# A change to a kernel

A Trainium2 kernel in Tile. Each change is traced through the code before it is run; then its result is given, and at the end why.

## The inputs

From the reference program:

~~~python
D_MODEL = 1024
BATCH = 1
SEQ = 1024
DEPTH = 2
CHUNK = 64
Q_BLOCK = 128
N_MIXERS = 2
ATTN_HEADS = 8
ATTN_HEAD_DIM = D_MODEL // (2 * ATTN_HEADS)
ATTN_V_DIM = 2 * ATTN_HEAD_DIM
ROPE_THETA = 10000.0
LAMBDA_STD = 0.1
D_RNN = D_MODEL
RG_BLOCK = 256
RG_HEADS = D_RNN // RG_BLOCK
CONV_WIDTH = 4
RG_C = 8.0
D_FF = 4 * D_MODEL
NORM_EPS = 1e-6
SUBLN_EPS = 1e-5
kernel_name = "hybrid_diffattn_rglru_streaming"
_first_inputs = setup_inputs
_narrow_inputs = setup_inputs
~~~

The reference program's inputs, by name, type and shape:

~~~text
x: float32 [1, 1024, 1024]
mix_norm_g: float32 [2, 1024]
mlp_norm_g: float32 [2, 1024]
attn_w_qkv: float32 [1, 1024, 3072]
attn_w_o: float32 [1, 1024, 1024]
attn_lq1: float32 [1, 64]
attn_lk1: float32 [1, 64]
attn_lq2: float32 [1, 64]
attn_lk2: float32 [1, 64]
attn_subln_g: float32 [1, 128]
rec_w_x: float32 [1, 1024, 1024]
rec_w_y: float32 [1, 1024, 1024]
rec_conv_w: float32 [1, 4, 1024]
rec_conv_b: float32 [1, 1024]
rec_w_a: float32 [1, 4, 256, 256]
rec_b_a: float32 [1, 1024]
rec_w_i: float32 [1, 4, 256, 256]
rec_b_i: float32 [1, 1024]
rec_lambda: float32 [1, 1024]
rec_w_o: float32 [1, 1024, 1024]
mlp_w1: float32 [2, 1024, 4096]
mlp_w2: float32 [2, 4096, 1024]
final_norm_g: float32 [1024]
~~~

## The kernel

This version passes the check below. Lines that stand in the diff are not repeated here, as marked.

~~~python
import math
from contextlib import ExitStack
import numpy as np
import concourse.bass as bass
import concourse.tile as tile
from concourse import mybir
from concourse.masks import make_identity
F32 = mybir.dt.float32
F32R = mybir.dt.float32r
AF = mybir.ActivationFunctionType
ALU = mybir.AluOpType
AX = mybir.AxisListType
P = 128
D = 1024
S = 1024
NK = D // P
NT = S // P
H = 8
HD = 64
DFF = 4096
CH = 512
EPS = 1e-6
SUBLN_EPS = 1e-5
LAMBDA_INIT = 0.8 - 0.6 * math.exp(-0.3 * 0)
NEG = -3.0e38
def rope_tables():
    inv = np.float32(1.0) / np.power(10000.0, np.arange(0, HD, 2) / HD).astype(np.float32)
    ang = np.arange(S, dtype=np.float32)[:, None] * inv[None, :]
    cos = np.cos(ang.astype(np.float64)).astype(np.float32).T
    sin = np.sin(ang.astype(np.float64)).astype(np.float32).T
    c = np.concatenate([cos, cos, cos, cos], axis=0)
    s = np.concatenate([-sin, sin, -sin, sin], axis=0)
    return np.ascontiguousarray(c), np.ascontiguousarray(s)
class Trunk:
    def __init__(self, ctx, tc, ins, out):
        self.tc, self.nc, self.ins, self.out = tc, tc.nc, ins, out
# ... lines 37 to 45 stand in the diff
    def raw(self, src, shape):
        t = self.t4("raw", F32, shape, "R")
        self.nc.sync.dma_start(out=t, in_=src)
# ... lines 49 to 65 stand in the diff
        mm = self.nc.tensor.matmul
        mm(out, lh, rh, start=start, stop=False)
        mm(out, lh, rl, start=False, stop=False)
# ... lines 69 to 75 stand in the diff
        make_identity(nc, self.ident)
        self.ones = c.tile([P, 1], F32, name="ones")
# ... lines 78 to 104 stand in the diff
        for i, n in enumerate(("attn_lq1", "attn_lk1", "attn_lq2", "attn_lk2")):
            nc.sync.dma_start(out=l4[:, i, :], in_=ins[n].to_broadcast([P, HD]))
        pr = self.t4("lpr", F32, (P, 2, HD))
        nc.vector.tensor_tensor(out=pr, in0=l4[:, 0::2, :], in1=l4[:, 1::2, :], op=ALU.mult)
        sm = self.sm("lsum", 2, 1)
        nc.vector.tensor_reduce(out=sm, in_=pr, axis=AX.X, op=ALU.add)
        base = self.sm("lbase", 2, 1)
        nc.vector.memset(base, math.e)
        ex = self.sm("lexp", 2, 1)
        nc.gpsimd.tensor_tensor(out=ex, in0=base, in1=sm, op=ALU.pow)
        self.neglam = self.const.tile([P, 1], F32, name="neglam")
        nc.vector.scalar_tensor_tensor(out=self.neglam, in0=ex[:, 1:2], scalar=LAMBDA_INIT, in1=ex[:, 0:1],
                                       op0=ALU.subtract, op1=ALU.subtract)
    def rsqrt_small(self, src, scale, eps, w):
        nc = self.nc
        ms = self.sm("ms", w)
        nc.vector.tensor_scalar(out=ms, in0=src, scalar1=scale, scalar2=eps, op0=ALU.mult, op1=ALU.add)
# ... lines 122 to 150 stand in the diff
        nc.vector.scalar_tensor_tensor(out=lo, in0=src, scalar=col, in1=hi.bitcast(F32), op0=ALU.mult, op1=ALU.subtract)
    def norm_begin(self):
        self.new_xg = [None] * NK
        self.ssacc = None
    def norm_block(self, k, x, gname, g0):
        nc = self.nc
        hi, lo = self.t4("xgh", F32R), self.t4("xgl", F32R)
        self.scaled_split(x, self.vec(gname, g0 + k), hi, lo)
        self.new_xg[k] = (hi, lo)
        if self.ssacc is None:
            self.ssacc = self.t4("ssacc")
            nc.scalar.activation(out=self.ssacc, in_=x, func=AF.Square)
        else:
# ... lines 164 to 175 stand in the diff
            for j in range(4):
                t = half * 4 + j
                nc.tensor.matmul(pb[:, j * P : (j + 1) * P], r[:, t : t + 1].to_broadcast([P, P]), self.ident,
# ... lines 179 to 186 stand in the diff
            a, b = wh[:, k, sel], wl[:, k, sel]
            for half in range(2):
                cs = slice(half * CH, (half + 1) * CH)
                mm(ps[:, cs], a, xh[:, cs], start=(k == 0), stop=False)
                mm(ps[:, cs], a, xl[:, cs], start=False, stop=False)
# ... lines 192 to 223 stand in the diff
        for d in range(4):
            s = d ^ 1
            nc.scalar.activation(out=sw[d * 32 : d * 32 + 32], in_=ps[s * 32 : s * 32 + 32], func=AF.Copy, scale=scale)
        q = self.t4(name)
        nc.vector.scalar_tensor_tensor(out=q, in0=ps, scalar=scale, in1=self.cos, op0=ALU.mult, op1=ALU.mult)
# ... lines 229 to 268 stand in the diff
            j1 = min(i + 1, j0 + 4)
# ... lines 270 to 317 stand in the diff
        for half in range(2):
            xt = [self.raw(x[t * P : (t + 1) * P, :], (P, D)) for t in range(half * 4, half * 4 + 4)]
            for k in range(NK):
                ps = self.acc1()
# ... lines 322 to 340 stand in the diff
        nc.vector.scalar_tensor_tensor(out=u, in0=ps, scalar=0.0, in1=rb, op0=ALU.max, op1=ALU.mult)
        hh, hl = self.t4("hh", F32R), self.t4("hl", F32R)
        nc.scalar.activation(out=hh, in_=u, func=AF.Square)
        nc.gpsimd.tensor_tensor(out=u, in0=u, in1=u, op=ALU.mult)
        nc.vector.tensor_tensor(out=hl, in0=u, in1=hh.bitcast(F32), op=ALU.subtract)
        return hh, hl
# ... lines 347 to 400 stand in the diff
        nc.vector.tensor_tensor(out=na, in0=lam, in1=neg, op=ALU.min)
        base = self.sm("rc_b", 8, 1)
        nc.vector.memset(base, math.e)
        e = self.sm("rc_e", 8, 1)
        nc.gpsimd.tensor_tensor(out=e, in0=base, in1=na, op=ALU.pow)
        d = self.sm("rc_d", 8, 1)
        nc.vector.tensor_scalar(out=d, in0=e, scalar1=2.0, scalar2=None, op0=ALU.add)
        nc.vector.reciprocal(out=d, in_=d)
        z = self.sm("rc_z", 8, 1)
        nc.vector.tensor_tensor(out=z, in0=e, in1=d, op=ALU.mult)
        z2 = self.sm("rc_z2", 8, 1)
        nc.vector.tensor_tensor(out=z2, in0=z, in1=z, op=ALU.mult)
        s = self.sm("rc_s", 8, 1)
        nc.vector.tensor_scalar(out=s, in0=z2, scalar1=1.0 / 21, scalar2=None, op0=ALU.mult)
        for m in range(19, 1, -2):
            nc.vector.scalar_tensor_tensor(out=s, in0=s, scalar=1.0 / m, in1=z2, op0=ALU.add, op1=ALU.mult)
        nc.vector.scalar_tensor_tensor(out=s, in0=s, scalar=1.0, in1=z, op0=ALU.add, op1=ALU.mult)
        mx = self.sm("rc_m", 8, 1)
# ... lines 419 to 508 stand in the diff
            self.norm_block(m, self.x[m], "mix_norm_g", 8)
        self.mlp(0, to_rec, False)
        def to_mlp(m):
            if m == 0:
                self.norm_begin()
# ... lines 514 to 520 stand in the diff
def build(tc, ins, out):
    with ExitStack() as ctx:
        Trunk(ctx, tc, ins, out).run(ctx)
def kernel(**inputs):
    import concourse.bacc as bacc
    from concourse.bass_utils import run_bass_kernel_spmd
    nc = bacc.Bacc("TRN2", target_bir_lowering=False, num_devices=1, dynamic_dma_scratch_size=1024)
    arrays, ins = {}, {}
    for name in _INS:
        a = np.ascontiguousarray(inputs[name])
        arrays[f"in_{name}_dram"] = a
        ins[name] = nc.dram_tensor(f"in_{name}_dram", a.shape, mybir.dt.from_np(a.dtype), kind="ExternalInput").ap()
    out = nc.dram_tensor("out_dram", (1, S, D), F32, kind="ExternalOutput").ap()
    with tile.TileContext(nc) as tc:
        build(tc, ins, out)
    r = run_bass_kernel_spmd(nc, [arrays], core_ids=[0])
    return r.results[0]["out_dram"]
~~~

## The check

Each version is built for the chip and then run in the instruction-level simulator with its race detector on. The run must end, and the outputs must be finite and agree with the reference within bounds. A version can fail by a data race, a semaphore race, a deadlock, NaN or inf, wrong values, a read of memory that it has not written, or a refusal by the build. The simulator fills memory that was never written with NaN and refuses most reads of bytes that still belong to an earlier tile. Tile gives a tile its slot at its first write; tiles of one tag take their slots in the order in which the code first writes them, while other ready work may be reordered; a deadlock over slots is found when the kernel is built.

## Change 1, to the kernel above

~~~diff
--- before.py
+++ after.py
@@ -37,9 +37,11 @@
         self.const = ctx.enter_context(tc.tile_pool(name="const", bufs=1))
         self.big = ctx.enter_context(tc.tile_pool(name="big", bufs=1))
         self.small = ctx.enter_context(tc.tile_pool(name="small", bufs=4))
-        self.ps = ctx.enter_context(tc.tile_pool(name="ps", bufs=3, space=bass.MemoryType.PSUM))
+        self.ps = ctx.enter_context(tc.tile_pool(name="ps", bufs=1, space=bass.MemoryType.PSUM))
         self.ps1 = ctx.enter_context(tc.tile_pool(name="ps1", bufs=2, space=bass.MemoryType.PSUM))
         self.n = 0
+        self.turn = 0
+        self.w_lo = None
     def t4(self, name, dt=F32, shape=(P, 1024), tag="T"):
         self.n += 1
         return self.big.tile(list(shape), dt, tag=tag, name=f"{name}_{self.n}", bufs=BUFS[tag])
@@ -49,17 +51,23 @@
         return t
     def sm(self, name, w, bufs=4):
         return self.small.tile([P, w], F32, tag=name, name=name, bufs=bufs)
-    def acc2(self):
+    def acc2(self, tag=None):
         self.n += 1
-        return self.ps.tile([P, 1024], F32, tag="S", name=f"acc_{self.n}")
+        if tag is None:
+            self.turn += 1
+            tag = "SSG"[self.turn % 3]
+        return self.ps.tile([P, 1024], F32, tag=tag, name=f"acc_{self.n}", bufs={"S": 2, "G": 1}[tag])
     def acc1(self):
         self.n += 1
         return self.ps1.tile([P, 512], F32, tag="B", name=f"acb_{self.n}")
-    def split(self, src, shape, name, lo_eng=None, tag="T"):
+    def split(self, src, shape, name, tag="T", hi_eng=None, lo_eng=None):
         nc = self.nc
         hi = self.t4(name + "h", F32R, shape, tag)
         lo = self.t4(name + "l", F32R, shape, tag)
-        nc.scalar.activation(out=hi, in_=src, func=AF.Copy)
+        if hi_eng is None:
+            nc.scalar.activation(out=hi, in_=src, func=AF.Copy)
+        else:
+            hi_eng.tensor_copy(out=hi, in_=src)
         (lo_eng or nc.vector).tensor_tensor(out=lo, in0=src, in1=hi.bitcast(F32), op=ALU.subtract)
         return hi, lo
     def mm3(self, out, lh, ll, rh, rl, start, stop):
@@ -69,7 +77,7 @@
         mm(out, ll, rh, start=False, stop=stop)
     def w_cols(self, w, c0):
         raw = self.raw(w[:, c0 : c0 + P].rearrange("(k p) m -> p k m", p=P), (P, NK, P))
-        return self.split(raw, (P, NK, P), "w", self.nc.vector, "W")
+        return self.split(raw, (P, NK, P), "w", "W", lo_eng=self.w_lo)
     def setup(self):
         nc, ins, c = self.nc, self.ins, self.const
         self.ident = c.tile([P, P], F32, name="ident")
@@ -78,27 +86,25 @@
         nc.vector.memset(self.ones, 1.0)
         self.mhalf = c.tile([P, NT], F32, name="mhalf")
         nc.vector.memset(self.mhalf, -0.5)
-    def load_columns(self):
+    def load_columns(self, names, part):
         nc, ins, c = self.nc, self.ins, self.const
         rows = self.t4("rows", F32, (P, P))
         at = 0
-        self.col = {}
-        for name, n in (("mix_norm_g", 16), ("mlp_norm_g", 16), ("rec_conv_w", 32), ("rec_conv_b", 8),
-                        ("rec_b_a", 8), ("rec_b_i", 8), ("rec_lambda", 8), ("attn_subln_g", 1)):
-            nc.sync.dma_start(out=rows[at : at + n], in_=ins[name].rearrange("a (k p) -> (a k) p", p=P)
-                              if name != "rec_conv_w" else ins[name].rearrange("o a (k p) -> (o a k) p", p=P))
-            self.col[name] = at
+        for name in names:
+            src = ins[name]
+            src = src.rearrange("o a (k p) -> (o a k) p", p=P) if len(src.shape) == 3 else src.rearrange("a (k p) -> (a k) p", p=P)
+            n = src.shape[0]
+            nc.sync.dma_start(out=rows[at : at + n], in_=src)
+            self.col[name] = (part, at)
             at += n
         ps = self.acc1()
         nc.tensor.transpose(ps[:, :at], rows[:at], self.ident[:at, :at])
-        self.cols = c.tile([P, P], F32, name="cols")
-        nc.vector.tensor_copy(out=self.cols[:, :at], in_=ps[:, :at])
-        self.g08 = c.tile([P, 1], F32, name="g08")
-        nc.vector.tensor_scalar(out=self.g08, in0=self.vec("attn_subln_g", 0), scalar1=1.0 - LAMBDA_INIT,
-                                scalar2=None, op0=ALU.mult)
-    def vec(self, name, k):
-        at = self.col[name] + k
-        return self.cols[:, at : at + 1]
+        cols = c.tile([P, at], F32, name=f"cols{part}")
+        nc.vector.tensor_copy(out=cols, in_=ps[:, :at])
+        self.cols.append(cols)
+    def vec(self, name, k, n=1):
+        part, at = self.col[name]
+        return self.cols[part][:, at + k : at + k + n]
     def lambda_full(self):
         nc, ins = self.nc, self.ins
         l4 = self.t4("l4", F32, (P, 4, HD))
@@ -122,29 +128,19 @@
         r = self.sm("rstd", w)
         nc.gpsimd.tensor_tensor(out=r, in0=ms, in1=self.mhalf[:, :w], op=ALU.pow)
         return r
-    def load_norm_transpose(self):
-        nc, ins = self.nc, self.ins
-        x = ins["x"][0]
-        self.xg = [None] * NK
-        xn = []
-        for t in range(NT):
-            xt = self.t4("xin")
-            nc.scalar.dma_start(out=xt, in_=x[t * P : (t + 1) * P, :])
-            sq = self.t4("xsq")
-            ss = self.sm("ss", 1)
-            nc.scalar.activation(out=sq, in_=xt, func=AF.Square, accum_out=ss)
-            r = self.rsqrt_small(ss, 1.0 / D, EPS, 1)
-            nc.vector.tensor_scalar(out=xt, in0=xt, scalar1=r, scalar2=None, op0=ALU.mult)
-            xn.append(xt)
+    def load_transpose(self, t):
+        nc = self.nc
+        ts = slice(t * P, (t + 1) * P)
+        xt = self.raw(self.ins["x"][0][ts, :], (P, D))
+        ps = self.acc2("S")
         for k in range(NK):
-            self.xg[k] = (self.t4("xgh", F32R), self.t4("xgl", F32R))
-        for half in range(2):
-            cs = slice(half * CH, (half + 1) * CH)
-            for k in range(NK):
-                ps = self.acc1()
-                for j in range(4):
-                    nc.tensor.transpose(ps[:, j * P : (j + 1) * P], xn[half * 4 + j][:, k * P : (k + 1) * P], self.ident)
-                self.scaled_split(ps, self.vec("mix_norm_g", k), self.xg[k][0][:, cs], self.xg[k][1][:, cs])
+            nc.tensor.transpose(ps[:, k * P : (k + 1) * P], xt[:, k * P : (k + 1) * P], self.ident)
+            self.scaled_split(ps[:, k * P : (k + 1) * P], self.vec("mix_norm_g", k), self.xg[k][0][:, ts], self.xg[k][1][:, ts])
+        sq = self.t4("xsq")
+        nc.scalar.activation(out=sq, in_=xt, func=AF.Square, accum_out=self.ss[:, t : t + 1])
+        ms = self.sm("ms", 1)
+        nc.vector.tensor_scalar(out=ms, in0=self.ss[:, t : t + 1], scalar1=1.0 / D, scalar2=EPS, op0=ALU.mult, op1=ALU.add)
+        nc.gpsimd.tensor_tensor(out=self.rs[:, t : t + 1], in0=ms, in1=self.mhalf[:, :1], op=ALU.pow)
     def scaled_split(self, src, col, hi, lo):
         nc = self.nc
         nc.scalar.activation(out=hi, in_=src, func=AF.Copy, scale=col)
@@ -164,12 +160,8 @@
             sq = self.t4("sq")
             nc.scalar.activation(out=sq, in_=x, func=AF.Square)
             nc.vector.tensor_tensor(out=self.ssacc, in0=self.ssacc, in1=sq, op=ALU.add)
-    def norm_end(self):
-        nc = self.nc
-        ps = self.acc1()
-        for j in range(NT):
-            nc.tensor.matmul(ps[:, j : j + 1], self.ssacc[:, j * P : (j + 1) * P], self.ones, start=True, stop=True)
-        r = self.rsqrt_small(ps[:, :NT], 1.0 / D, EPS, NT)
+    def spread(self, r):
+        nc = self.nc
         rb = self.t4("rstdb")
         for half in range(2):
             pb = self.acc1()
@@ -179,8 +171,13 @@
                                  start=True, stop=True)
             nc.scalar.activation(out=rb[:, half * CH : (half + 1) * CH], in_=pb, func=AF.Copy)
         return rb
-    def gemm_block(self, wh, wl, xs, sel):
-        ps = self.acc2()
+    def norm_end(self):
+        nc = self.nc
+        ps = self.acc1()
+        for j in range(NT):
+            nc.tensor.matmul(ps[:, j : j + 1], self.ssacc[:, j * P : (j + 1) * P], self.ones, start=True, stop=True)
+        return self.spread(self.rsqrt_small(ps[:, :NT], 1.0 / D, EPS, NT))
+    def gemm_steps(self, ps, wh, wl, xs, sel):
         n = len(xs)
         mm = self.nc.tensor.matmul
         for k, (xh, xl) in enumerate(xs):
@@ -192,32 +189,52 @@
             for half in range(2):
                 cs = slice(half * CH, (half + 1) * CH)
                 mm(ps[:, cs], b, xh[:, cs], start=False, stop=(k == n - 1))
+            yield
+    def gemm_block(self, wh, wl, xs, sel):
+        ps = self.acc2()
+        for _ in self.gemm_steps(ps, wh, wl, xs, sel):
+            pass
         return ps
     def proj_block(self, w, c0):
         wh, wl = self.w_cols(w, c0)
         return self.gemm_block(wh, wl, self.xg, slice(0, P))
-    def project_v(self):
+    def load_and_project_v(self):
         nc, w = self.nc, self.ins["attn_w_qkv"][0]
-        self.v = [self.t4("v") for _ in range(NT)]
+        self.xg = [(self.t4("xgh", F32R), self.t4("xgl", F32R)) for _ in range(NK)]
+        self.ss = self.const.tile([P, NT], F32, name="ss0")
+        self.rs = self.const.tile([P, NT], F32, name="rs0")
+        self.v = []
         for c in range(2):
             parts = []
+            if c == 0:
+                self.load_transpose(0)
             for k2 in range(NK // 2):
                 raw = self.raw(w[k2 * 256 : (k2 + 1) * 256, 2 * D + c * CH : 2 * D + (c + 1) * CH]
                                .rearrange("(k p) m -> p k m", p=P), (P, 2, CH))
-                parts.append(self.split(raw, (P, 2, CH), "wv", nc.vector))
-            for t2 in range(NT // 2):
-                ps = self.acc2()
-                for tt in range(2):
-                    t = t2 * 2 + tt
-                    ts = slice(t * P, (t + 1) * P)
-                    for k in range(NK):
-                        wh, wl = parts[k // 2]
-                        xh, xl = self.xg[k]
-                        self.mm3(ps[:, tt * CH : (tt + 1) * CH], xh[:, ts], xl[:, ts], wh[:, k % 2, :], wl[:, k % 2, :],
-                                 k == 0, k == NK - 1)
-                for tt in range(2):
-                    nc.scalar.activation(out=self.v[t2 * 2 + tt][:, c * CH : (c + 1) * CH],
-                                         in_=ps[:, tt * CH : (tt + 1) * CH], func=AF.Copy)
+                parts.append(self.split(raw, (P, 2, CH), "wv"))
+            if c == 0:
+                self.load_transpose(1)
+            vt = [self.t4("v", F32, (P, 2, CH)) for _ in range(NT // 2)]
+            for t in range(NT):
+                ts = slice(t * P, (t + 1) * P)
+                ps = self.acc1()
+                for k in range(NK):
+                    wh, wl = parts[k // 2]
+                    xh, xl = self.xg[k]
+                    self.mm3(ps, xh[:, ts], xl[:, ts], wh[:, k % 2, :], wl[:, k % 2, :], k == 0, k == NK - 1)
+                if c == 0 and t + 2 < NT:
+                    self.load_transpose(t + 2)
+                nc.scalar.activation(out=vt[t // 2][:, t % 2, :], in_=ps, func=AF.Copy, scale=self.rs[:, t : t + 1])
+            self.v.append(vt)
+    def load_rope(self):
+        nc = self.nc
+        cos, sin = rope_tables()
+        self.cos, self.sin = self.t4("cos"), self.t4("sin")
+        nc.sync.dma_start(out=self.cos, in_=nc.inline_tensor(cos, name="rope_cos").ap())
+        nc.sync.dma_start(out=self.sin, in_=nc.inline_tensor(sin, name="rope_sin").ap())
+        rb = self.spread(self.rs)
+        nc.vector.tensor_tensor(out=self.cos, in0=self.cos, in1=rb, op=ALU.mult)
+        nc.gpsimd.tensor_tensor(out=self.sin, in0=self.sin, in1=rb, op=ALU.mult)
     def rope(self, ps, scale, name):
         nc = self.nc
         sw = self.t4("sw")
@@ -229,40 +246,69 @@
         nc.gpsimd.tensor_tensor(out=sw, in0=sw, in1=self.sin, op=ALU.mult)
         nc.vector.tensor_tensor(out=q, in0=q, in1=sw, op=ALU.add)
         return q
-    def project_qk(self):
+    def proj_steps(self, h, tag):
         nc, w = self.nc, self.ins["attn_w_qkv"][0]
-        self.q, self.k = [], []
-        for h in range(H):
-            self.q.append(self.rope(self.proj_block(w, h * P), HD ** -0.5, "q"))
-            self.k.append(self.rope(self.proj_block(w, D + h * P), 1.0, "k"))
+        lo, hi = slice(0, HD), slice(HD, P)
+        wq = self.w_cols(w, h * P)
+        ps = self.acc2(tag)
+        yield from self.gemm_steps(ps, *wq, self.xg, slice(0, P))
+        q = self.rope(ps, HD ** -0.5, "q")
+        qs = [self.t4("qs", F32R), self.t4("qs", F32R)]
+        for c in range(2):
+            a, b = (lo, hi) if c == 0 else (hi, lo)
+            nc.vector.tensor_copy(out=qs[c][a], in_=q[a])
+            nc.vector.tensor_tensor(out=qs[c][b], in0=q[a], in1=qs[c][a].bitcast(F32), op=ALU.subtract)
+        wk = self.w_cols(w, D + h * P)
+        ps = self.acc2(tag)
+        yield from self.gemm_steps(ps, *wk, self.xg, slice(0, P))
+        k = self.rope(ps, 1.0, "k")
+        k1 = self.t4("k1", F32R)
+        nc.vector.tensor_copy(out=k1, in_=k)
+        k2 = [self.t4("k2", F32R), self.t4("k2", F32R)]
+        for c in range(2):
+            a, b = (lo, hi) if c == 0 else (hi, lo)
+            nc.vector.tensor_tensor(out=k2[c][a], in0=k[a], in1=k1[a].bitcast(F32), op=ALU.subtract)
+            nc.scalar.activation(out=k2[c][b], in_=k1[a].bitcast(F32), func=AF.Copy)
+        self.qk[h] = (qs, k1, k2)
     def scores(self, h, i):
         nc = self.nc
         n = (i + 1) * P
-        q, k = self.q[h], self.k[h]
+        qs, k1, k2 = self.qk[h]
         sums = self.sm("sums", 2)
         nmax = self.sm("nmax", 2)
-        pt = []
-        for c in range(2):
+        p = [self.t4("p"), self.t4("p")]
+        cols = slice(i * P, (i + 1) * P)
+        def products(c, out):
             rows = slice(c * HD, (c + 1) * HD)
-            ps = self.acc2()
             for c0 in range(0, n, CH):
                 c1 = min(n, c0 + CH)
-                nc.tensor.matmul(ps[:, c0:c1], q[rows, i * P : (i + 1) * P], k[rows, c0:c1], start=True, stop=True)
-            nc.vector.memset(ps[0:64, n - 64 : n], NEG)
-            nc.vector.tensor_reduce(out=nmax[:, c : c + 1], in_=ps[:, :n], axis=AX.X, op=ALU.max, negate=True)
-            p = self.t4("p")
-            nc.scalar.activation(out=p[:, :n], in_=ps[:, :n], func=AF.Exp, bias=nmax[:, c : c + 1],
+                nc.tensor.matmul(out[:, c0:c1], qs[c][:, cols], k2[c][:, c0:c1], start=True, stop=False)
+                nc.tensor.matmul(out[:, c0:c1], qs[c][rows, cols], k1[rows, c0:c1], start=False, stop=True)
+        def exps(c, src):
+            nc.scalar.activation(out=p[c][:, :n], in_=src, func=AF.Exp, bias=nmax[:, c : c + 1],
                                  accum_out=sums[:, c : c + 1])
-            pt.append(p)
-        r = self.sm("rsum", 2)
+        if n <= CH:
+            ps = self.acc2("S").rearrange("p (c n) -> p c n", c=2)
+            for c in range(2):
+                products(c, ps[:, c, :])
+            nc.vector.memset(ps[0:64, :, n - 64 : n], NEG)
+            nc.vector.tensor_reduce(out=nmax, in_=ps[:, :, :n], axis=AX.X, op=ALU.max, negate=True)
+            for c in range(2):
+                exps(c, ps[:, c, :n])
+        else:
+            for c in range(2):
+                ps = self.acc2("S")
+                products(c, ps)
+                nc.vector.memset(ps[0:64, n - 64 : n], NEG)
+                nc.vector.tensor_reduce(out=nmax[:, c : c + 1], in_=ps[:, :n], axis=AX.X, op=ALU.max, negate=True)
+                exps(c, ps[:, :n])
+        r = self.sm("rsum", 2, 8)
         nc.vector.reciprocal(out=r, in_=sums)
-        c2 = self.sm("c2", 1)
-        nc.vector.tensor_tensor(out=c2, in0=r[:, 1:2], in1=self.neglam, op=ALU.mult)
-        p1, p2 = pt
-        nc.scalar.activation(out=p1[:, :n], in_=p1[:, :n], func=AF.Copy, scale=r[:, 0:1])
-        nc.vector.scalar_tensor_tensor(out=p1[:, :n], in0=p2[:, :n], scalar=c2, in1=p1[:, :n], op0=ALU.mult, op1=ALU.add)
-        return p1
-    def weighted(self, h, i, a, o4):
+        f = self.sm("fac", 1)
+        nc.vector.scalar_tensor_tensor(out=f, in0=sums[:, 0:1], scalar=r[:, 1:2], in1=self.neglam, op0=ALU.mult, op1=ALU.mult)
+        nc.vector.scalar_tensor_tensor(out=p[0][:, :n], in0=p[1][:, :n], scalar=f, in1=p[0][:, :n], op0=ALU.mult, op1=ALU.add)
+        return p[0], r
+    def weighted(self, h, i, a, r, o4, ss):
         nc = self.nc
         aT = self.t4("aT")
         for j0 in range(0, i + 1, 4):
@@ -270,48 +316,62 @@
             ps = self.acc1()
             for j in range(j0, j1):
                 nc.tensor.transpose(ps[:, (j - j0) * P : (j - j0 + 1) * P], a[:, j * P : (j + 1) * P], self.ident)
-            if j0 == 0:
-                nc.vector.tensor_copy(out=aT[:, j0 * P : j1 * P], in_=ps[:, : (j1 - j0) * P])
-            else:
-                nc.scalar.activation(out=aT[:, j0 * P : j1 * P], in_=ps[:, : (j1 - j0) * P], func=AF.Copy)
+            nc.scalar.activation(out=aT[:, j0 * P : j1 * P], in_=ps[:, : (j1 - j0) * P], func=AF.Copy)
         ps = self.acc1()
+        v = self.v[h // 4]
+        e = slice((h % 4) * P, (h % 4 + 1) * P)
         for j in range(i + 1):
-            nc.tensor.matmul(ps[:, :P], aT[:, j * P : (j + 1) * P], self.v[j][:, h * P : (h + 1) * P],
-                             start=(j == 0), stop=(j == i))
-        nc.vector.tensor_copy(out=o4[:, i % 4, :], in_=ps[:, :P])
-    def subln(self, h, g, o4, oh, ol):
-        nc = self.nc
-        sq = self.t4("osq", F32, (P, 4, P))
-        nc.scalar.activation(out=sq, in_=o4, func=AF.Square)
-        ss = self.sm("oss", 4)
-        nc.vector.tensor_reduce(out=ss, in_=sq, axis=AX.X, op=ALU.add)
+            nc.tensor.matmul(ps[:, :P], aT[:, j * P : (j + 1) * P], v[j // 2][:, j % 2, e], start=(j == 0), stop=(j == i))
+        nc.scalar.activation(out=o4[:, i % 4, :], in_=ps[:, :P], func=AF.Copy, scale=r[:, 0:1])
+        sq = self.sm("osq", P, 2)
+        nc.scalar.activation(out=sq, in_=o4[:, i % 4, :], func=AF.Square, accum_out=ss[:, i % 4 : i % 4 + 1])
+    def subln(self, g, o4, ss, o):
+        nc = self.nc
         r = self.rsqrt_small(ss, 1.0 / P, SUBLN_EPS, 4)
-        nc.vector.tensor_tensor(out=o4, in0=o4, in1=r[:, :, None].to_broadcast([P, 4, P]), op=ALU.mult)
+        nc.gpsimd.tensor_tensor(out=o4, in0=o4, in1=r[:, :, None].to_broadcast([P, 4, P]), op=ALU.mult)
         ps = self.acc1()
         for j in range(4):
             nc.tensor.transpose(ps[:, j * P : (j + 1) * P], o4[:, j, :], self.ident)
-        cs = slice(g * CH, (g + 1) * CH)
-        self.scaled_split(ps, self.g08, oh[:, cs], ol[:, cs])
+        nc.scalar.activation(out=o[:, g * CH : (g + 1) * CH], in_=ps, func=AF.Copy, scale=self.g08)
     def attention(self):
         nc = self.nc
-        self.os = []
+        self.qk = [None] * H
+        self.w_lo = nc.gpsimd
+        o = [None] * H
         pend = []
         def drain(keep):
             while len(pend) > keep:
-                h, i, a, o4, oh, ol = pend.pop(0)
-                self.weighted(h, i, a, o4)
+                h, i, a, r, o4, ss = pend.pop(0)
+                self.weighted(h, i, a, r, o4, ss)
                 if i % 4 == 3:
-                    self.subln(h, i // 4, o4, oh, ol)
+                    self.subln(i // 4, o4, ss, o[h])
+        def out_steps():
+            self.os = [self.split(o[h], (P, S), "o", lo_eng=nc.gpsimd) for h in range(4)]
+            yield from self.reload_x_transposed()
+            yield from self.out_steps(self.os, self.ins["attn_w_o"][0], 0, None, "G")
+        for _ in self.proj_steps(0, "S"):
+            pass
         for h in range(H):
-            oh, ol = self.t4("oh", F32R), self.t4("ol", F32R)
-            self.os.append((oh, ol))
+            fill, steps = (self.proj_steps(h + 1, "G"), 16) if h + 1 < H else (out_steps(), 16 + 32)
+            o[h] = self.t4("o")
+            done = 0
             for i in range(NT):
                 if i % 4 == 0:
                     o4 = self.t4("o4", F32, (P, 4, P))
-                a = self.scores(h, i)
-                pend.append((h, i, a, o4, oh, ol))
+                    ss = self.sm("oss", 4)
+                a, r = self.scores(h, i)
+                pend.append((h, i, a, r, o4, ss))
                 drain(2)
-        drain(0)
+                upto = steps * (i + 1) * (i + 6) // 112
+                while done < upto and next(fill, 0) is None:
+                    done += 1
+            if h == H - 1:
+                drain(0)
+            for _ in fill:
+                pass
+            self.qk[h] = None
+        self.os = [self.split(o[h], (P, S), "o", lo_eng=nc.gpsimd) for h in range(4, H)]
+        self.w_lo = None
     def reload_x_transposed(self):
         nc, x = self.nc, self.ins["x"][0]
         self.x = [self.t4("x") for _ in range(NK)]
@@ -322,19 +382,24 @@
                 for j in range(4):
                     nc.tensor.transpose(ps[:, j * P : (j + 1) * P], xt[j][:, k * P : (k + 1) * P], self.ident)
                 nc.scalar.activation(out=self.x[k][:, half * CH : (half + 1) * CH], in_=ps, func=AF.Copy)
-    def out_group(self, blocks, w, r0, done=None):
+                yield
+    def out_steps(self, blocks, w, r0, done=None, tag=None):
         nc = self.nc
         nb = len(blocks)
-        for pair in range(4):
-            raw = self.raw(w[r0 : r0 + nb * P, pair * 256 : (pair + 1) * 256].rearrange("(k p) m -> p k m", p=P),
-                           (P, nb, 256))
-            wh, wl = self.split(raw, (P, nb, 256), "wo", nc.vector, "W")
-            for j in range(2):
-                m = pair * 2 + j
-                ps = self.gemm_block(wh, wl, blocks, slice(j * P, (j + 1) * P))
+        width = 1024 // nb
+        for c0 in range(0, D, width):
+            raw = self.raw(w[r0 : r0 + nb * P, c0 : c0 + width].rearrange("(k p) m -> p k m", p=P), (P, nb, width))
+            wh, wl = self.split(raw, (P, nb, width), "wo", "W", lo_eng=self.w_lo)
+            for j in range(width // P):
+                m = c0 // P + j
+                ps = self.acc2(tag)
+                yield from self.gemm_steps(ps, wh, wl, blocks, slice(j * P, (j + 1) * P))
                 nc.vector.tensor_tensor(out=self.x[m], in0=self.x[m], in1=ps, op=ALU.add)
                 if done is not None:
                     done(m)
+    def out_group(self, blocks, w, r0, done=None):
+        for _ in self.out_steps(blocks, w, r0, done):
+            pass
     def mlp_hidden(self, ps, rb):
         nc = self.nc
         u = self.t4("u")
@@ -347,54 +412,66 @@
     def mlp(self, layer, done, last):
         nc = self.nc
         w1, w2 = self.ins["mlp_w1"][layer], self.ins["mlp_w2"][layer]
+        NG = DFF // CH
+        self.xg = self.new_xg
         rb = None
-        NG = DFF // CH
+        prev = None
         for g in range(NG):
             hs = []
-            if rb is None:
-                self.xg = self.new_xg
             for b in range(4):
                 ps = self.proj_block(w1, g * CH + b * P)
                 if rb is None:
                     rb = self.norm_end()
                 hs.append(self.mlp_hidden(ps, rb))
-            if last and g == NG - 1:
-                self.final_group(hs, w2, g * CH)
-            else:
-                self.out_group(hs, w2, g * CH, done if g == NG - 1 else None)
+            if prev is not None:
+                self.out_group(prev, w2, (g - 1) * CH)
+            prev = hs
+        if last:
+            self.final_group(prev, w2, (NG - 1) * CH)
+        else:
+            self.out_group(prev, w2, (NG - 1) * CH, done)
     def final_group(self, hs, w, r0):
         nc = self.nc
         gb = self.raw(self.ins["final_norm_g"][None, :].to_broadcast([P, D]), (P, D))
-        xn = []
-        for t in range(NT):
+        ws = []
+        for f in range(4):
+            raw = self.raw(w[r0 + f * P : r0 + (f + 1) * P, :], (P, D))
+            ws.append(self.split(raw, (P, D), "w2"))
+        def turned(t):
             ps = self.acc2()
             for k in range(NK):
                 nc.tensor.transpose(ps[:, k * P : (k + 1) * P], self.x[k][:, t * P : (t + 1) * P], self.ident)
             a = self.t4("xn")
             nc.scalar.activation(out=a, in_=ps, func=AF.Copy)
-            xn.append(a)
-        ws = []
-        for f in range(4):
-            raw = self.raw(w[r0 + f * P : r0 + (f + 1) * P, :], (P, D))
-            ws.append(self.split(raw, (P, D), "w2", nc.vector))
+            return a
+        xn = []
         for t in range(NT):
             ts = slice(t * P, (t + 1) * P)
             ps = self.acc2()
-            for f in range(4):
-                for c in range(2):
-                    cs = slice(c * CH, (c + 1) * CH)
+            for c in range(2):
+                cs = slice(c * CH, (c + 1) * CH)
+                for f in range(4):
                     self.mm3(ps[:, cs], hs[f][0][:, ts], hs[f][1][:, ts], ws[f][0][:, cs], ws[f][1][:, cs], f == 0, f == 3)
-            nc.vector.tensor_tensor(out=xn[t], in0=xn[t], in1=ps, op=ALU.add)
+            if t == 0:
+                xn.append(turned(0))
+            if t + 1 < NT:
+                xn.append(turned(t + 1))
             sq = self.t4("fsq")
-            ss = self.sm("fss", 1)
-            nc.scalar.activation(out=sq, in_=xn[t], func=AF.Square, accum_out=ss)
-            r = self.rsqrt_small(ss, 1.0 / D, EPS, 1)
-            nc.vector.scalar_tensor_tensor(out=xn[t], in0=xn[t], scalar=r, in1=gb, op0=ALU.mult, op1=ALU.mult)
-            nc.sync.dma_start(out=self.out[0, ts, :], in_=xn[t])
+            ss = self.sm("fss", 2)
+            for c in range(2):
+                cs = slice(c * CH, (c + 1) * CH)
+                nc.vector.tensor_tensor(out=xn[t][:, cs], in0=xn[t][:, cs], in1=ps[:, cs], op=ALU.add)
+                nc.scalar.activation(out=sq[:, cs], in_=xn[t][:, cs], func=AF.Square, accum_out=ss[:, c : c + 1])
+            st = self.sm("fst", 1)
+            nc.vector.tensor_tensor(out=st, in0=ss[:, 0:1], in1=ss[:, 1:2], op=ALU.add)
+            r = self.rsqrt_small(st, 1.0 / D, EPS, 1)
+            for c in range(2):
+                cs = slice(c * CH, (c + 1) * CH)
+                nc.vector.scalar_tensor_tensor(out=xn[t][:, cs], in0=xn[t][:, cs], scalar=r, in1=gb[:, cs], op0=ALU.mult, op1=ALU.mult)
+                (nc.sync if c == 0 else nc.scalar).dma_start(out=self.out[0, ts, cs], in_=xn[t][:, cs])
     def rec_constants(self):
         nc = self.nc
-        at = self.col["rec_lambda"]
-        lam = self.cols[:, at : at + 8]
+        lam = self.vec("rec_lambda", 0, 8)
         neg = self.sm("rc_n", 8, 1)
         nc.vector.tensor_scalar(out=neg, in0=lam, scalar1=-1.0, scalar2=None, op0=ALU.mult)
         na = self.sm("rc_a", 8, 1)
@@ -419,90 +496,100 @@
         nc.vector.tensor_scalar(out=mx, in0=neg, scalar1=0.0, scalar2=4.0, op0=ALU.max, op1=ALU.mult)
         self.sp4 = self.const.tile([P, 8], F32, name="sp4")
         nc.vector.scalar_tensor_tensor(out=self.sp4, in0=s, scalar=8.0, in1=mx, op0=ALU.mult, op1=ALU.add)
+    def conv(self, ps, c, rb):
+        nc = self.nc
+        xp = self.t4("xp")
+        nc.vector.tensor_tensor(out=xp, in0=ps, in1=rb, op=ALU.mult)
+        xb = self.t4("xb")
+        cw = lambda i: self.vec("rec_conv_w", i * 8 + c)
+        nc.scalar.activation(out=xb, in_=xp, func=AF.Identity, scale=cw(3), bias=self.vec("rec_conv_b", c))
+        for i in range(3):
+            d = 3 - i
+            nc.vector.scalar_tensor_tensor(out=xb[:, d:], in0=xp[:, : S - d], scalar=cw(i), in1=xb[:, d:],
+                                           op0=ALU.mult, op1=ALU.add)
+        return xb, self.split(xb, (P, S), "xb", lo_eng=nc.gpsimd)
+    def gelu2(self, ps, rb):
+        nc = self.nc
+        y = self.t4("y")
+        nc.vector.tensor_tensor(out=y, in0=ps, in1=rb, op=ALU.mult)
+        t = self.t4("gt")
+        nc.scalar.activation(out=t, in_=y, func=AF.Square)
+        nc.gpsimd.tensor_scalar(out=t, in0=t, scalar1=0.044715, scalar2=1.0, op0=ALU.mult, op1=ALU.add)
+        nc.gpsimd.tensor_tensor(out=t, in0=t, in1=y, op=ALU.mult)
+        nc.scalar.activation(out=t, in_=t, func=AF.Tanh, scale=math.sqrt(2.0 / math.pi))
+        nc.vector.scalar_tensor_tensor(out=y, in0=t, scalar=1.0, in1=y, op0=ALU.add, op1=ALU.mult)
+        return y
+    def lru(self, psr, psi, c, xb):
+        nc = self.nc
+        T = self.t4("T")
+        nc.scalar.activation(out=T, in_=psr, func=AF.Sigmoid, bias=self.vec("rec_b_a", c))
+        ig = self.t4("ig")
+        nc.scalar.activation(out=ig, in_=psi, func=AF.Sigmoid, bias=self.vec("rec_b_i", c))
+        nc.scalar.activation(out=T, in_=T, func=AF.Tanh, scale=self.sp4[:, c : c + 1])
+        w = self.t4("w")
+        nc.gpsimd.tensor_scalar(out=w, in0=T, scalar1=-1.0, scalar2=-1.0, op0=ALU.mult, op1=ALU.add)
+        nc.vector.reciprocal(out=w, in_=w)
+        sq = self.t4("sq2")
+        nc.scalar.activation(out=sq, in_=T, func=AF.Sqrt, scale=4.0)
+        nc.vector.scalar_tensor_tensor(out=T, in0=T, scalar=1.0, in1=w, op0=ALU.subtract, op1=ALU.mult)
+        nc.gpsimd.tensor_tensor(out=ig, in0=ig, in1=xb, op=ALU.mult)
+        nc.vector.scalar_tensor_tensor(out=sq, in0=sq, scalar=-1.0, in1=w, op0=ALU.mult, op1=ALU.mult)
+        nc.vector.tensor_tensor(out=sq, in0=sq, in1=ig, op=ALU.mult)
+        nc.vector.tensor_tensor_scan(out=w, data0=T, data1=sq, initial=0.0, op0=ALU.mult, op1=ALU.add)
+        return w
     def recurrent(self, done):
         nc, ins = self.nc, self.ins
         wx, wy, wo = ins["rec_w_x"][0], ins["rec_w_y"][0], ins["rec_w_o"][0]
+        self.xg = self.new_xg
+        self.w_lo = nc.gpsimd
         rb = None
-        ys = []
+        prev = None
         for n in range(4):
             rg = self.t4("raw", F32, (P, 2, 2, 256), "R")
             for gi, g in enumerate(("rec_w_a", "rec_w_i")):
                 nc.sync.dma_start(out=rg[:, gi], in_=ins[g][0, n].rearrange("(k p) m -> p k m", p=P))
-            wgh, wgl = self.split(rg, (P, 2, 2, 256), "wg", nc.vector)
-            xbs, xss, gates = [], [], []
-            if rb is None:
-                self.xg = self.new_xg
+            wgh, wgl = self.split(rg, (P, 2, 2, 256), "wg")
+            xbs, xss, gates, hs = [], [], [], []
             for j in range(2):
                 c = 2 * n + j
                 ps = self.proj_block(wx, c * P)
                 if rb is None:
                     rb = self.norm_end()
-                xp = self.t4("xp")
-                nc.vector.tensor_tensor(out=xp, in0=ps, in1=rb, op=ALU.mult)
-                xb = self.t4("xb")
-                cw = lambda i: self.vec("rec_conv_w", i * 8 + c)
-                nc.scalar.activation(out=xb, in_=xp, func=AF.Identity, scale=cw(3), bias=self.vec("rec_conv_b", c))
-                for i in range(3):
-                    d = 3 - i
-                    nc.vector.scalar_tensor_tensor(out=xb[:, d:], in0=xp[:, : S - d], scalar=cw(i), in1=xb[:, d:],
-                                                   op0=ALU.mult, op1=ALU.add)
+                xb, xs = self.conv(ps, c, rb)
                 xbs.append(xb)
-                xss.append(self.split(xb, (P, S), "xb", nc.gpsimd))
+                xss.append(xs)
+            gates.append(self.gelu2(self.proj_block(wy, 2 * n * P), rb))
             for j in range(2):
-                ps = self.proj_block(wy, (2 * n + j) * P)
-                y = self.t4("y")
-                nc.vector.tensor_tensor(out=y, in0=ps, in1=rb, op=ALU.mult)
-                t = self.t4("gt")
-                nc.scalar.activation(out=t, in_=y, func=AF.Square)
-                nc.gpsimd.tensor_scalar(out=t, in0=t, scalar1=0.044715, scalar2=1.0, op0=ALU.mult, op1=ALU.add)
-                nc.gpsimd.tensor_tensor(out=t, in0=t, in1=y, op=ALU.mult)
-                nc.scalar.activation(out=t, in_=t, func=AF.Tanh, scale=math.sqrt(2.0 / math.pi))
-                nc.vector.scalar_tensor_tensor(out=y, in0=t, scalar=1.0, in1=y, op0=ALU.add, op1=ALU.mult)
-                gates.append(y)
-            for j in range(2):
-                c = 2 * n + j
                 sel = slice(j * P, (j + 1) * P)
                 psr = self.gemm_block(wgh[:, 0], wgl[:, 0], xss, sel)
-                T = self.t4("T")
-                nc.scalar.activation(out=T, in_=psr, func=AF.Sigmoid, bias=self.vec("rec_b_a", c))
                 psi = self.gemm_block(wgh[:, 1], wgl[:, 1], xss, sel)
-                ig = self.t4("ig")
-                nc.scalar.activation(out=ig, in_=psi, func=AF.Sigmoid, bias=self.vec("rec_b_i", c))
-                nc.scalar.activation(out=T, in_=T, func=AF.Tanh, scale=self.sp4[:, c : c + 1])
-                w = self.t4("w")
-                nc.gpsimd.tensor_scalar(out=w, in0=T, scalar1=-1.0, scalar2=-1.0, op0=ALU.mult, op1=ALU.add)
-                nc.vector.reciprocal(out=w, in_=w)
-                sq = self.t4("sq2")
-                nc.scalar.activation(out=sq, in_=T, func=AF.Sqrt, scale=4.0)
-                nc.vector.scalar_tensor_tensor(out=T, in0=T, scalar=1.0, in1=w, op0=ALU.subtract, op1=ALU.mult)
-                nc.gpsimd.tensor_tensor(out=ig, in0=ig, in1=xbs[j], op=ALU.mult)
-                nc.vector.scalar_tensor_tensor(out=sq, in0=sq, scalar=-1.0, in1=w, op0=ALU.mult, op1=ALU.mult)
-                nc.vector.tensor_tensor(out=sq, in0=sq, in1=ig, op=ALU.mult)
-                nc.vector.tensor_tensor_scan(out=w, data0=T, data1=sq, initial=0.0, op0=ALU.mult, op1=ALU.add)
-                nc.vector.scalar_tensor_tensor(out=w, in0=gates[j], scalar=0.5, in1=w, op0=ALU.mult, op1=ALU.mult)
-                ys.append(self.split(w, (P, S), "ys", nc.gpsimd))
-            if n % 2 == 1:
-                self.out_group(ys, wo, (n // 2) * 512, done if n == 3 else None)
-                ys = []
+                hs.append(self.lru(psr, psi, 2 * n + j, xbs[j]))
+            gates.append(self.gelu2(self.proj_block(wy, (2 * n + 1) * P), rb))
+            if prev is not None:
+                self.out_group(prev, wo, (n - 1) * 256)
+            prev = []
+            for j in range(2):
+                nc.vector.scalar_tensor_tensor(out=hs[j], in0=gates[j], scalar=0.5, in1=hs[j], op0=ALU.mult, op1=ALU.mult)
+                prev.append(self.split(hs[j], (P, S), "ys", lo_eng=nc.gpsimd))
+        self.out_group(prev, wo, 3 * 256, done)
+        self.w_lo = None
     def run(self, ctx):
         nc, tc = self.nc, self.tc
         self.setup()
-        self.load_columns()
-        self.load_norm_transpose()
-        self.project_v()
+        self.col, self.cols = {}, []
+        self.load_columns(("mix_norm_g",), 0)
+        self.load_and_project_v()
+        self.load_columns(("mlp_norm_g", "rec_conv_w", "rec_conv_b", "rec_b_a", "rec_b_i", "rec_lambda", "attn_subln_g"), 1)
+        self.g08 = self.const.tile([P, 1], F32, name="g08")
+        self.nc.vector.tensor_scalar(out=self.g08, in0=self.vec("attn_subln_g", 0), scalar1=1.0 - LAMBDA_INIT,
+                                     scalar2=None, op0=ALU.mult)
         self.lambda_full()
-        cos, sin = rope_tables()
-        self.cos, self.sin = self.t4("cos"), self.t4("sin")
-        nc.sync.dma_start(out=self.cos, in_=nc.inline_tensor(cos, name="rope_cos").ap())
-        nc.sync.dma_start(out=self.sin, in_=nc.inline_tensor(sin, name="rope_sin").ap())
-        self.project_qk()
+        self.load_rope()
+        self.rec_constants()
         self.attention()
-        self.reload_x_transposed()
         wo = self.ins["attn_w_o"][0]
-        self.out_group(self.os[:4], wo, 0)
         self.norm_begin()
-        self.out_group(self.os[4:], wo, 512, lambda m: self.norm_block(m, self.x[m], "mlp_norm_g", 0))
-        self.rec_constants()
+        self.out_group(self.os, wo, 512, lambda m: self.norm_block(m, self.x[m], "mlp_norm_g", 0))
         def to_rec(m):
             if m == 0:
                 self.norm_begin()
@@ -514,7 +601,7 @@
             self.norm_block(m, self.x[m], "mlp_norm_g", 8)
         self.recurrent(to_mlp)
         self.mlp(1, None, True)
-BUFS = {"R": 4, "W": 6, "T": 42}
+BUFS = {"R": 3, "W": 4, "T": 47}
 _INS = ["x", "mix_norm_g", "mlp_norm_g", "attn_w_qkv", "attn_w_o", "attn_lq1", "attn_lk1", "attn_lq2", "attn_lk2",
         "attn_subln_g", "rec_w_x", "rec_w_y", "rec_conv_w", "rec_conv_b", "rec_w_a", "rec_b_a", "rec_w_i", "rec_b_i",
         "rec_lambda", "rec_w_o", "mlp_w1", "mlp_w2", "final_norm_g"]
~~~

### Trace

1. The diff, hunk by hunk.
 - Pools: `ps` becomes tags S (2 buffers) and G (1), each tile [P, 1024] F32; `turn` and `w_lo` are added.
 - `split` gains `hi_eng`; `w_cols` takes `lo_eng=self.w_lo`.
 - `load_columns` runs in two parts, with tiles `cols0` and `cols1`; `vec` gains `n`.
 - `load_transpose`, `load_and_project_v` and `load_rope` replace normalise-first loading; tiles `ss0` and `rs0` are new.
 - `gemm_steps`, `proj_steps` and `out_steps` are generators run inside `attention`.
 - `scores` uses split q and k, and normalisation moves to `weighted`.
 - `reload_x_transposed` gains a `yield`.
 - `mlp`, `final_group` and `recurrent` are re-pipelined; `rec_constants` moves before attention.
 - `BUFS` goes from R 4, W 6, T 42 to R 3, W 4, T 47.

2. PSUM space. A [P, 1024] F32 tile is 4 KiB, or two banks. S takes 2 × 2 = 4 banks, G takes 2, and B takes 2 × 1 = 2. The sum is 8, the number of banks the Trainium skill's PSUM page gives per partition. It fits exactly.

3. SBUF space. The tags R, W and T hold 54 slots of 4096 bytes, 221184 bytes. With 32-byte rounding, the const tiles are ident 512, `cols0` 64, `cols1` 81 × 4 = 324 rounded to 352, and seven small ones (ones, mhalf, ss0, rs0, g08, neglam, sp4) 224: 1152 in all. The printed small tags are osq 1024, rsum 256, seven four-buffer tags (ms, rstd, sums, nmax, fac, oss, and fss) 896, fst 128, three lambda tiles 96, and nine printed or implied rc tiles 288: 2688. The total is 225024 bytes. The kernel sets `dynamic_dma_scratch_size=1024`; 224 KiB less 1 KiB is 228352 bytes. That leaves 3328 bytes, so no refusal follows from the printed lines.

4. Does each column reach its reader? Part 0 writes 16 rows, and `transpose(ps[:, :at], rows[:at], self.ident[:at, :at])` fills `cols0`. Part 1 writes 16 + 32 + 8 + 8 + 8 + 8 + 1 = 81 rows, at most 128. `load_transpose` uses only `mix_norm_g`, from part 0. `rec_constants` and `g08` come after part 1. Nothing is read unwritten.

5. Loading. Trip t = 0 multiplies columns 0–127 of `xg`, after `load_transpose(0)`. `load_transpose(1)` also precedes the loop, and trip t emits `load_transpose(t + 2)`, so t = 3 finds block 3 loaded at t = 1, and t = 7 finds block 7 loaded at t = 5. `rs[:, t]` is written before the copy that scales by it. Row scaling is deferred: v takes `scale=self.rs[:, t : t + 1]`, and the rope tables are multiplied by `spread(self.rs)`. Algebraically the result is the same.

6. Are the split scores correct? For c = 0, `qs[0]` holds q_hi in rows 0–63 and q_lo in rows 64–127; `k2[0]` holds k_lo in rows 0–63 and k_hi in rows 64–127. The full product is q_hi·k_lo + q_lo·k_hi, and the second matmul, on `rows`, adds q_hi·k_hi. For c = 1 the halves swap and match. Each half of the merged tile is one 512-column bank, so its `start=True` clears only its own bank's bits. The factor is s0 · (1/s1) · neglam, then `scale=r[:, 0:1]` divides by s0, which reproduces p1/s0 + neglam · p2/s1.

7. Does T run out in attention? At h = 3, i = 7 the live tiles are xg 16, v 8, cos and sin 2, qk 5, next qs 2, o 4, p at most 4, aT 1, o4 1: 43. At h = 6 v is down to 4 and o is up to 7: 42. Both are at most 47, and `project`-time peaks are lower.

8. Does G cycle? Only the generator takes G during attention, and one generator is live per head. At h = 2 the step quota `16 * (i + 1) * (i + 6) // 112` runs 0, 2, 3, 5, 7, 9, 12, 14 and the trailing `for _ in fill` completes the remainder. The q accumulator is read by `rope` before the k one is written, so one buffer suffices.

9. R has dropped to 3: how many raw tiles are held at once? `w_cols`, `load_transpose` and the `wv` loop each read a raw tile completely before needing many more; `final_group` holds `gb` plus one in turn. The remaining user is `reload_x_transposed`, run in head 7's fill:
`xt = [self.raw(x[t * P : (t + 1) * P, :], (P, D)) for t in range(half * 4, half * 4 + 4)]`
`raw` allocates with `self.t4("raw", F32, shape, "R")` and at once writes by `dma_start`. For half = 0 that makes four R tiles, t = 0 to 3, against three slots.

10. Run by hand. Once earlier raw tiles are released, the DMAs of xt[0], xt[1] and xt[2] take the three slots. The DMA of xt[3] waits for one of them to be released. A release waits for every reader: xt[0] is read by `transpose(ps[:, j * P : (j + 1) * P], xt[j][:, k * P : (k + 1) * P], self.ident)` with j = 0 at every k from 0 to 7.

11. Could reordering finish those readers without xt[3]? Each k writes its own `self.acc1()`, and B has two buffers. Tiles for k = 0 and k = 1 can take their j = 0 to 2 transposes. The k = 2 tile needs the k = 0 tile released, which needs its activation copy, which reads all four quarters of `ps`, including the j = 3 quarter from xt[3]. So xt[3] waits on xt[0], xt[0] on k = 2's transpose, that on k = 0's copy, and that on xt[3]. No order escapes the cycle. Nor can xt[1] or xt[2] be released first, since their readers span the same eight tiles. With R = 4 all four fitted; the new constant removes the fourth.

12. The remaining places, briefly. In `recurrent`, the second `lru` holds at most x 8, xg 16, rb 1, wg 2, xb 2, xss 4, gates 1, hs 1, prev 4 and four temporaries: 43. In `mlp` x, xg, rb, prev and hs reach 41 plus u. W's four slots hold two weight pairs. New GpSimd operands, such as `o4` and `hi` and `lo`, lie in SBUF.

13. Weighing. Arithmetic, PSUM and SBUF space close on the lines given. The R cycle holds on every schedule, and a cycle over slots is found at build, before any value is computed. The expected result is a deadlock reported while building, in the x reload with four raw tiles and three R slots.

Verdict before the run: it deadlocks (chance of passing: 3 in 100).

### Result

The version deadlocked.

~~~text
DeadlockException: Deadlock detected!
Tile raw_682_4406 (needed by I-4407, InstDMACopy from kernel.py::50) is waiting for a slot of tag 'R' of pool 'big' (bufs=3); all of that tag's slots are held by raw_679_4400, raw_680_4402, raw_681_4404.
Tile acc_713_4561 (needed by I-4562, InstMatmult from kernel.py::285) is waiting for a slot of tag 'S' of pool 'ps' (bufs=2); all of that tag's slots are held by acc_687_4424, acc_699_4502.
Tile acb_689_4439 (needed by I-4440, InstMatmult from kernel.py::318) is waiting for a slot of tag 'B' of pool 'ps1' (bufs=2); all of that tag's slots are held by acb_683_4408, acb_684_4414.
If the tiles on a line above must be live at the same time, raise bufs= for their tag or give some of them another tag.
  line 621, in kernel: with tile.TileContext(nc) as tc:
~~~

## Trying a fix

Steps 9 to 11 found this: raw_682 is xt[3], and raw_679 to raw_681 fill R's three slots. The waiting acb_689 belongs to `weighted`, not to k = 2. One raw tile should carry four row blocks for two k; a fourth R slot would exceed step 3's spare 3328 bytes.

~~~diff
--- before.py
+++ after.py
@@ -377,9 +377,11 @@
         self.x = [self.t4("x") for _ in range(NK)]
         for half in range(2):
-            xt = [self.raw(x[t * P : (t + 1) * P, :], (P, D)) for t in range(half * 4, half * 4 + 4)]
             for k in range(NK):
+                if k % 2 == 0:
+                    xt = self.raw(x[half * CH : (half + 1) * CH, k * P : (k + 2) * P].rearrange("(t p) d -> p t d", p=P),
+                                  (P, 4, 2 * P))
                 ps = self.acc1()
                 for j in range(4):
-                    nc.tensor.transpose(ps[:, j * P : (j + 1) * P], xt[j][:, k * P : (k + 1) * P], self.ident)
+                    nc.tensor.transpose(ps[:, j * P : (j + 1) * P], xt[:, j, (k % 2) * P : (k % 2 + 1) * P], self.ident)
                 nc.scalar.activation(out=self.x[k][:, half * CH : (half + 1) * CH], in_=ps, func=AF.Copy)
                 yield
~~~

Each transpose group now needs one raw tile, which its two k steps release, so no reader waits for a fourth R slot. The tile stays 4096 bytes, the space total is unchanged, and the generator still yields 16 times. The new risk is the indexing, which keeps rows half * 512 + j * 128 and columns k * 128. A second slot cycle or a value fault that the deadlock hid remains possible, but the T counts leave room. Chance of passing: 87 in 100.

The patched version passed the check.

The run confirms that the cycle is gone, and the new indexing gives values within bounds, though the patched version was not run on a chip. The patch cures the fault and gives up no part of the change.

## Why change 1 failed

Tiles that must be live together need as many slots of their tag, and a slot is released only after the last access to its tile, read or write. That fits the code and the printed message. Before the change the same list of four raw tiles met `"R": 4`, so each had a slot, and the two B tiles could always be filled and copied out.

On a chip. The build stops while the instructions are being ordered, so no program exists and nothing reaches a chip.

The trace in hindsight. Steps 9 to 11 decided the case. In step 11 the third request for a B slot is the one in `weighted`, which the code emits before k = 2; the cycle closes all the same through k = 0 and 1.

Step 7's 43 is a fair tally for its listed tiles: in `proj_steps`, after the k projection, the next head holds qs 2, k, k1 and k2 2, six tiles rather than two, but by then the current head's five qk tiles have had their last reader. The patched version keeps T at 47 and passes, so 47 slots suffice.

Step 9 is false in "The remaining user is `reload_x_transposed`": `out_steps` and the `rg` tile of `recurrent` also take R tiles, but each is read by its own split alone, so the conclusion stands.

The patched version leaves the tags and sizes of step 3 as they were and builds, so the SBUF space suffices; the run does not test each term of that sum.

To carry over. When a change lowers a tag's `bufs`, find every set of that tag's tiles that must be live together, such as a list whose readers interleave across all of its tiles, and compare the set's size with the new count, including helpers moved into another loop.
